# A change to a kernel

A Trainium2 kernel in raw Bass for eight cores. Each change is traced through the code before it is run; then its result is given, and at the end why.

## The inputs

From the reference program:

~~~python
D_MODEL = 1024
BATCH = 8
SEQ = 2048
DEPTH = 1
DELTA_HEAD_DIM = 128
DELTA_WIDTH = D_MODEL // 2
N_DELTA_HEADS = DELTA_WIDTH // DELTA_HEAD_DIM
SHORT_CONV = 5
CHUNK = 64
POOL_WINDOWS = (2, 4, 8, 16)
N_POOL_GROUPS = len(POOL_WINDOWS)
POOL_WIDTH = D_MODEL - DELTA_WIDTH
POOL_GROUP_DIM = POOL_WIDTH // N_POOL_GROUPS
MIX_WIDTH = DELTA_WIDTH + POOL_WIDTH
IN_COLS = 4 * DELTA_WIDTH + 4 * N_DELTA_HEADS + POOL_WIDTH
N_EXPERTS = 16
EC_CAPACITY = 2
EXPERT_FF = 2 * D_MODEL
RMS_EPS = 1e-6
def setup_inputs(seed: int = 0) -> dict:
    key = jax.random.key(seed)
    ks = jax.random.split(key, 20)
    H = N_DELTA_HEADS
    nrm = lambda k, shape, fan_in: jax.random.normal(k, shape, jnp.float32) * (fan_in ** -0.5)
    gain = lambda k, shape: 1.0 + 0.02 * jax.random.normal(k, shape, jnp.float32)
    def dt_bias(k):
        dt = jnp.exp(jax.random.uniform(k, (DEPTH, H), jnp.float32, math.log(1e-3), math.log(1e-1)))
        return dt + jnp.log(-jnp.expm1(-dt))
    return {
        'x': jax.random.normal(ks[0], (BATCH, SEQ, D_MODEL), jnp.float32),
        'norm_mix_w': gain(ks[1], (DEPTH, D_MODEL)),
        'w_in': nrm(ks[2], (DEPTH, D_MODEL, IN_COLS), D_MODEL),
        'conv_w': nrm(ks[3], (DEPTH, SHORT_CONV, 3 * DELTA_WIDTH), SHORT_CONV),
        'a_log_fwd': jnp.log(jax.random.uniform(ks[4], (DEPTH, H), jnp.float32, 1.0, 16.0)),
        'dt_bias_fwd': dt_bias(ks[5]),
        'a_log_bwd': jnp.log(jax.random.uniform(ks[6], (DEPTH, H), jnp.float32, 1.0, 16.0)),
        'dt_bias_bwd': dt_bias(ks[7]),
        'head_norm_w': gain(ks[8], (DEPTH, DELTA_HEAD_DIM)),
        'pool_w': nrm(ks[9], (DEPTH, N_POOL_GROUPS, POOL_GROUP_DIM, POOL_GROUP_DIM), POOL_GROUP_DIM),
        'pool_scale': gain(ks[10], (DEPTH, POOL_WIDTH)),
        'w_out': nrm(ks[11], (DEPTH, MIX_WIDTH, D_MODEL), MIX_WIDTH),
        'norm_ffn_w': gain(ks[12], (DEPTH, D_MODEL)),
        'router_w': nrm(ks[13], (DEPTH, D_MODEL, N_EXPERTS), D_MODEL),
        'expert_w_gate': nrm(ks[14], (DEPTH, N_EXPERTS, D_MODEL, EXPERT_FF), D_MODEL),
        'expert_w_up': nrm(ks[15], (DEPTH, N_EXPERTS, D_MODEL, EXPERT_FF), D_MODEL),
        'expert_w_down': nrm(ks[16], (DEPTH, N_EXPERTS, EXPERT_FF, D_MODEL), EXPERT_FF),
        'norm_final_w': gain(ks[17], (D_MODEL,)),
    }
~~~

## The kernel

This version passes the check below. Parts that the changes do not touch are left out, as marked.

~~~python
import numpy as np
from contextlib import ExitStack
import concourse.bass as bass
import concourse.mybir as mybir
# ... lines 5 to 10 stand in the diff
T = 2048
D = 1024
NTC = 16
H = 4
E = 16
CAP = 256
FF = 2048
# ... lines 18 to 20 left out
K = 1024
def host_consts():
# ... lines 23 to 30 left out
    c["neg_f"] = (-BIG * (f < p)).astype(np.float32)
    c["neg_b"] = (-BIG * (f > p)).astype(np.float32)
    c["str_f"] = (f > p).astype(np.float32)
# ... lines 34 to 39 stand in the diff
        hi = w - lo - 1
# ... lines 41 to 47 left out
CONST_NAMES = ["ident", "ut_f", "ut_b", "sl_f", "sl_b", "neg_f", "neg_b", "str_f", "str_b", "ones"]
# ... lines 49 to 55 left out
dm_mg0 dm_mg1 dm_dv0 dm_dv1 dm_em0 dm_em1 dm_ems0 dm_ems1 dm_kq0 dm_kq1 dm_ak0 dm_ak1 dm_at0 dm_at1
# ... lines 57 to 67 stand in the diff
    def din(name, shape, dt=F32):
        return nc.dram_tensor(name, list(shape), dt, kind="ExternalInput").ap()
    x_d = din("x", [T, D])
# ... lines 71 to 78 left out
    rw_d = din("router_wP", [128, 128])
    wg_d = din("wg", [E, D, FF])
    wu_d = din("wu", [E, D, FF])
# ... lines 82 to 89 stand in the diff
            return es.enter_context(nc.sbuf_tensor(name, list(shape), dt))
        S = {n: es.enter_context(nc.semaphore(n)) for n in SEM_NAMES}
        cst = {n: sb("k_" + n, [128, 128], F32) for n in CONST_NAMES}
# ... lines 93 to 99 stand in the diff
        hnw = sb("hnw_s", [128, 128], F32)
        psc = sb("psc", [128, 4], F32)
        pwb = sb("pwb", [128, 4, 128], BF16)
# ... lines 103 to 105 left out
        small = sb("small", [128, 64], F32)
        gsm = sb("gsm", [128, 16, 8], F32)
        bet = sb("bet", [128, 16, 8], F32)
        nbet = sb("nbet", [128, 16, 8], F32)
        exps = sb("exps", [128, 16, 24], F32)
        prob = sb("prob", [128, 16, 16], F32)
# ... lines 112 to 118 stand in the diff
            for s_ in shape[1:]:
                n *= s_
            nb = n * (4 if dt == F32 else 2)
            assert off % 4 == 0 and off + nb <= ARENA_B, (off, nb)
            v = arena[:, off // 2:(off + nb) // 2]
            if dt == F32:
                v = v.bitcast(F32)
            if len(shape) == 2:
                return v
            if len(shape) == 3:
                return v.rearrange("p (a b) -> p a b", b=shape[2])
            return v.rearrange("p (a b c) -> p a b c", b=shape[2], c=shape[3])
        OFF_A, OFF_B, OFF_C, OFF_D, OFF_E, OFF_F = 0, 64 * K, 96 * K, 128 * K, 144 * K, 160 * K
        ps = [es.enter_context(nc.psum_tensor("ps%d" % i, [128, 512], F32)) for i in range(8)]
        def pf(i):
            return ps[i][:, :]
        def pb16(i):
            return ps[i][:, :].bitcast(BF16)
# ... lines 137 to 142 stand in the diff
        RAWS = [RAW, view(OFF_D, [128, 2056], F32)]
        NWBC1 = view(OFF_A + 32 * K + 17408 + 8224, [128, D], F32)
        SB2 = view(OFF_A + 32 * K + 17408, [128, T + 32], F32)
# ... lines 146 to 154 left out
        XT = [view(OFF_F + i * 4 * K, [128, D], F32) for i in range(2)]
# ... lines 156 to 170 left out
        XIN = [S["x_in%d" % i] for i in range(4)]
# ... lines 172 to 203 left out
        OT = view(OFF_B, [128, 4, T], BF16)
# ... lines 205 to 245 stand in the diff
                if tc >= 2:
                    e.wait_ge(S["nx_xnt"], tc - 1)
                for dc in range(8):
# ... lines 249 to 327 left out
        def pe_delta(e):
# ... lines 329 to 340 left out
            for i in range(NTC):
# ... lines 342 to 370 left out
                for k in range(1, 7):
                    cur, nxt = (k - 1) % 2, k % 2
# ... lines 373 to 433 left out
        def pe_stage3(e):
            e.wait_ge(S["wo_in"], 16)
            for tc in range(-1, NTC + 1):
                t1 = tc + 1
# ... lines 438 to 466 left out
        def pe_topk(e):
# ... lines 468 to 474 left out
            op.then_inc(S["tk_st"], 1)
            e.wait_ge(S["tk_v"], TKV_SEL + 1)
            for tc in range(NTC):
                mms = [(onesb, t2) for t2 in range(tc)] + [(ltb, tc)]
# ... lines 479 to 570 stand in the diff
                    sc = 8 + 3 * (t1 % 2)
                    e.wait_ge(XIN[t1 % 4], 16 * (t1 // 4 + 1))
                    if t1 >= 1:
                        e.wait_ge(S["nx_sq"], t1)
# ... lines 575 to 651 left out
        def act_delta(e):
# ... lines 653 to 656 left out
            for i in range(NTC):
# ... lines 658 to 668 left out
                for k in range(1, 7):
                    nxt = k % 2
# ... lines 671 to 709 left out
        def act_stage3(e):
            for tc in range(NTC + 1):
                if tc < NTC:
                    b = tc % 2
                    sc = 56 + 3 * b
                    e.wait_ge(S["op_h"], 2 * tc + 2)
                    if tc >= 2:
                        e.wait_ge(S["n2_tr"], tc - 1)
# ... lines 718 to 724 stand in the diff
                    if tc >= 2:
                        e.wait_ge(S["rt_lg"], tc - 1)
                    for hb in range(2):
                        e.activation(out=XN2Ts[b][:, hb * 4:(hb + 1) * 4, :], in_=pf(4 + hb).rearrange("p (a b) -> p a b", b=128), func=AF.Copy).then_inc(S["n2_cp"], 1)
                if tc >= 1:
                    t0 = tc - 1
                    e.wait_ge(S["rt_v"], 4 * t0 + 2)
# ... lines 732 to 785 stand in the diff
            e.wait_ge(S["cc_exp"], 1)
            e.tensor_scalar(out=small[:, 0:8], in0=small[:, 0:8], scalar1=-1.0, scalar2=None, op0=ALU.mult).then_inc(S["cc_neg"], 1)
            e.wait_ge(S["nw_in"], 16)
            for tc in range(NTC):
                sc = 8 + 3 * (tc % 2)
# ... lines 791 to 869 left out
        def dve_delta(e):
# ... lines 871 to 873 left out
            for i in range(NTC):
# ... lines 875 to 889 left out
                for k in range(1, 7):
                    cur, nxt = (k - 1) % 2, k % 2
# ... lines 892 to 927 left out
        def dve_outnorm(e):
# ... lines 929 to 931 left out
            for n in range(NTC):
# ... lines 933 to 935 left out
                e.tensor_tensor(out=TMPO[:, :, :], in0=OACC[:, n, :, :], in1=OACC[:, n, :, :], op=ALU.mult).then_inc(S["on_v"], 1)
                e.wait_ge(S["on_v"], v0 + 1)
                e.tensor_reduce(out=small[:, 40:44], in_=TMPO[:, :, :], axis=AX.X, op=ALU.add).then_inc(S["on_v"], 1)
# ... lines 939 to 941 left out
                e.tensor_tensor(out=TMPO[:, :, :], in0=OACC[:, n, :, :], in1=small[:, 48:52].unsqueeze(2).to_broadcast([128, 4, 128]), op=ALU.mult).then_inc(S["on_v"], 1)
                e.wait_ge(S["on_v"], v0 + 4)
                if n > 0:
                    e.wait_ge(S["on_tr"], n)
                e.tensor_tensor(out=OGB[:, :], in0=TMPO[:, :, :].rearrange("p h d -> p (h d)"), in1=ZS[:, n, :], op=ALU.mult).then_inc(S["on_v"], 1)
        def dve_stage3(e):
            e.wait_ge(S["nw_in"], 32)
# ... lines 949 to 965 stand in the diff
                    e.wait_ge(S["rt_lg"], t0 + 1)
                    if t0 > 0:
                        e.wait_ge(S["rt_ex"], t0)
                        e.wait_ge(S["rt_v"], 4 * t0)
                    e.tensor_reduce(out=small[:, 52:53], in_=LG, axis=AX.X, op=ALU.max).then_inc(S["rt_v"], 1)
                    e.wait_ge(S["rt_v"], 4 * t0 + 1)
                    e.tensor_scalar(out=small[:, 53:54], in0=small[:, 52:53], scalar1=-1.0, scalar2=None, op0=ALU.mult).then_inc(S["rt_v"], 1)
                    e.wait_ge(S["rt_ex"], t0 + 1)
                    e.reciprocal(out=small[:, 55:56], in_=small[:, 54:55]).then_inc(S["rt_v"], 1)
                    e.wait_ge(S["rt_v"], 4 * t0 + 3)
# ... lines 976 to 981 stand in the diff
            n = 4
            for rnd in range(CAP // 8):
                e.wait_ge(S["tk_v"], n)
# ... lines 985 to 991 left out
            e.tensor_reduce(out=TH[0:16, :], in_=M8[0:16, :], axis=AX.X, op=ALU.min).then_inc(S["tk_v"], 1)
            n += 1
            e.wait_ge(S["tk_v"], n)
            e.tensor_scalar(out=SELT[0:16, :], in0=PF[0:16, :], scalar1=TH[0:16, 0:1], scalar2=None, op0=ALU.is_ge).then_inc(S["tk_v"], 1)
# ... lines 996 to 998 left out
            e.tensor_copy(out=selb[:, :, :], in_=SV).then_inc(S["tk_v"], 1)
            e.wait_ge(S["tk_pv"], 1)
            e.scalar_tensor_tensor(out=posm[:, :, :], in0=PV, scalar=1.0, in1=sel[:, :, :], op0=ALU.add, op1=ALU.mult).then_inc(S["tk_v"], 1)
# ... lines 1002 to 1036 stand in the diff
            e.dma_start(out=pwb[:, :, :].rearrange("p g d -> p (g d)"), in_=pw_d).then_inc(S["pw_in"], 16)
            e.wait_ge(S["c_in"], 16 * NCONST)
# ... lines 1039 to 1044 stand in the diff
            e.memset(RAW[:, :], 0.0).then_inc(S["raw_zero"], 1)
# ... lines 1046 to 1068 left out
        def pool_delta(e):
# ... lines 1070 to 1077 left out
            for i in range(NTC):
# ... lines 1079 to 1090 left out
                for c in CX:
                    e.wait_ge(S["dm_ak" + c.d], 6 * i + 5)
                    if i > 0:
# ... lines 1094 to 1141 stand in the diff
            e.dma_start(out=iota[:, :], in_=iota_d).then_inc(S["c_in"], 16)
            e.dma_start(out=invc[:, :], in_=invc_d).then_inc(S["c_in"], 16)
            e.dma_start(out=cw[:, :, :].rearrange("p c j -> p (c j)"), in_=cw_d).then_inc(S["c_in"], 16)
            e.dma_start(out=abp[:, :], in_=abp_d).then_inc(S["c_in"], 16)
# ... lines 1146 to 1169 stand in the diff
            @block.tensor
# ... lines 1171 to 1193 left out
            def _(e):
# ... lines 1195 to 1197 left out
                dve_pool(e)
# ... lines 1199 to 1204 stand in the diff
            @block.gpsimd
            def _(e):
                pool_front(e)
                pool_qkv(e)
# ... lines 1209 to 1215 stand in the diff
                sp_all(e)
    return nc
PLV_END = []
for _g in range(4):
# ... lines 1220 to 1225 stand in the diff
    x = f(inputs["x"])
    shared = {
# ... lines 1228 to 1238 left out
        "router_wP": f(np.asarray(inputs["router_w"][0]).reshape(8, 128, 16).transpose(1, 0, 2).reshape(128, 128)),
        "wg": f(inputs["expert_w_gate"][0]),
# ... lines 1241 to 1246 stand in the diff
# ... lines 1247 to 1259 left out
~~~

## The check

Each version is built for the chip and then run in the instruction-level simulator with its race detector on. The run must end, and the outputs must be finite and agree with the reference within bounds. A version can fail by a data race, a semaphore race, a deadlock, NaN or inf, wrong values, a read of memory that it has not written, or a refusal by the build. The simulator fills memory that was never written with NaN and refuses most reads of bytes that still belong to an earlier tile. The race detector takes semaphore waits and drains, with what follows from them, as order. Queue order serves between TensorE's matmuls and transposes, except in the row-tile case below; on another engine it does not order a compute instruction's write after an earlier compute instruction's read, whatever the distance. It also counts as data races, when nothing orders them, two engines on one PSUM bank and 32-partition quadrant, reads included; two matmuls from different row tiles of one tiling mode into one bank and quadrant; and two Pool instructions in which different Q7 cores both read or both write the same 16 partitions, the cores being counted from each operand's start partition. A wait on an engine's compute instruction covers its earlier compute instructions. Most reads of SBUF or PSUM bytes last written under another tensor's name are refused, padding included.

## Change 1, to the kernel above

~~~diff
--- before.py
+++ after.py
@@ -5,6 +5,7 @@
 from concourse.bass_utils import run_bass_kernel_spmd
 F32 = mybir.dt.float32
 BF16 = mybir.dt.bfloat16
+I32 = mybir.dt.int32
 ALU = mybir.AluOpType
 AF = mybir.ActivationFunctionType
 AX = mybir.AxisListType
@@ -34,6 +35,10 @@
     c["str_b"] = (f < p).astype(np.float32)
     c["ones"] = np.ones((128, 128), np.float32)
     c["iota"] = np.tile(np.arange(256, dtype=np.float32)[None, :], (128, 1))
+    tok = np.zeros((128, 16, 2), np.float32)
+    tok[:, :, 0] = 128 * np.arange(16)[None, :]
+    tok[:, :, 1] = np.arange(128)[:, None]
+    c["tok"] = tok.reshape(128, 32)
     invc = np.zeros((128, 4, 16), np.float32)
     for g, w in enumerate((2, 4, 8, 16)):
         lo = w // 2
@@ -57,11 +62,11 @@
 dm_r00 dm_r01 nm_at_mm0 nm_at_mm1 nm_ak_mm0 nm_ak_mm1 nm_at0 nm_at1 nm_ak0 nm_ak1 nm_rv0 nm_rv1 nm_r0 nm_r1
 dk_ek0 dk_ek1 dy_mm0 dy_mm1 dy_cp0 dy_cp1 dp_mm0 dp_mm1 dp_vn0 dp_vn1 do_mm0 do_mm1 ds_s0 ds_s1 ds_b0 ds_b1 do_acc0 do_acc1
 on_v on_rt on_tr on_cp
-wo_in x2_in0 x2_in1 op_mm op_h n2_sq n2_rt n2_v n2_bf n2_tr n2_cp rt_lg rt_v rt_ex
-wgu_in0 wgu_in1 wgu_in2 wgu_in3 wd_in0 wd_in1 wd_in2 wd_in3
+wo_in op_mm op_h n2_sq n2_rt n2_v n2_bf n2_tr n2_cp rt_lg rt_v rt_ex
+wgu_in0 wgu_in1 wgu_in2 wd_in0 wd_in1 wd_in2 pre_done
 tk_tr tk_pf tk_v tk_st tk_sc tk_pv
-e_p1 e_gt e_xg e_pt e_ptc e_h e_sg e_ht e_dn e_yg e_sc e_acv e_tmp e_acp
-fn_nw fn_act fn_v o_st0 o_st1
+st_h0 st_h1 st_h2 st_h3 st_x0 st_x1 tk_val e_oh e_lst e_idx e_rows0 e_rows1 e_tr e_xg e_h e_sg e_ht e_dn e_ys e_yd sc_rows
+fn_nw fn_in0 fn_in1 fn_in2 fn_in3 fn_act fn_v o_st0 o_st1
 """.split()
 def build_nc():
     nc = bass.Bass("TRN2", target_bir_lowering=False)
@@ -82,8 +87,13 @@
     wd_d = din("wd", [E, FF, D])
     cst_d = {n: din("c_" + n, [128, 128]) for n in CONST_NAMES}
     iota_d = din("c_iota", [128, 256])
+    tok_d = din("c_tok", [128, 32])
     invc_d = din("c_invc", [128, 64])
     out_d = nc.dram_tensor("out", [T, D], F32, kind="ExternalOutput").ap()
+    xn_d = nc.dram_tensor("xn_rows", [T, D], BF16).ap()
+    h_d = nc.dram_tensor("h_rows", [T, D], F32).ap()
+    pre_gu = nc.dram_tensor("pre_gu", [max(1, len(PRE)), 128, 2, 8, 1024], BF16).ap()
+    pre_dn = nc.dram_tensor("pre_dn", [max(1, len(PRE)), 128, 8, 1024], BF16).ap()
     es = ExitStack()
     with es:
         def sb(name, shape, dt):
@@ -93,7 +103,12 @@
         identb = sb("identb", [128, 128], BF16)
         onesb = sb("onesb", [128, 128], BF16)
         ltb = sb("ltb", [128, 128], BF16)
-        iota = sb("iota", [128, 256], F32)
+        iotab = sb("iotab", [128, 256], BF16)
+        tok = sb("tok", [128, 32], F32)
+        vals = sb("vals", [128, 16, 16, 5], BF16)
+        idx = sb("idx", [128, 16, 2], I32)
+        gate = sb("gate", [128, 16, 2], F32)
+        idxf = sb("idxf", [128, 2], F32)
         invc = sb("invc", [128, 64], F32)
         cw = sb("cw", [128, 12, 5], F32)
         abp = sb("abp_s", [128, 16], F32)
@@ -112,7 +127,7 @@
         sel = sb("sel", [128, 16, 16], F32)
         selb = sb("selb", [128, 16, 16], BF16)
         posm = sb("posm", [128, 16, 16], F32)
-        ARENA_B = 190 * 1024
+        ARENA_B = 189 * 1024 + 256
         arena = sb("arena", [128, ARENA_B // 2], BF16)
         def view(off, shape, dt):
             n = 1
@@ -137,6 +152,7 @@
         def v4(i):
             return ps[i][:, :].rearrange("p (h c) -> p h c", h=4)
         ident = cst["ident"]
+        iota = view(OFF_C, [128, 256], F32)
         XNT = view(OFF_A, [128, 8, T], BF16)
         WINP = [view(OFF_A + 32 * K + i * 8704, [128, 8, 528], BF16) for i in range(2)]
         RAW = view(OFF_A + 32 * K + 17408, [128, 2056], F32)
@@ -205,41 +221,41 @@
         TMPO = view(OFF_A + 32 * K, [128, 4, 128], F32)
         OGB = view(OFF_A + 34 * K, [128, 512], BF16)
         WOUT = view(OFF_B + 16 * K, [128, 8, D], BF16)
-        HACC = view(OFF_A, [128, NTC, D], F32)
-        XN2 = view(OFF_C, [128, NTC, D], BF16)
-        NWBC2 = view(OFF_D, [128, D], F32)
-        XN2Fs = [view(OFF_D + 4 * K, [128, D], F32), view(OFF_F + 8 * K, [128, D], F32)]
-        XN2Ts = [view(OFF_D + 8 * K, [128, 8, 128], F32), view(OFF_F + 12 * K, [128, 8, 128], F32)]
-        X2IN = [S["x2_in0"], S["x2_in1"]]
-        PF = view(OFF_B, [128, T], F32)
-        WORK = view(OFF_B + 8 * K, [128, T], F32)
-        SELT = view(OFF_B + 16 * K, [128, T], F32)
-        M8 = view(OFF_B + 24 * K, [128, 8], F32)
-        TH = view(OFF_B + 24 * K + 64, [128, 1], F32)
-        slot_off = [OFF_F, OFF_F + 12 * K, OFF_E + 4 * K, OFF_B + 20 * K]
-        NSLOT = 4
-        NPIECE = E * 8
-        WGs = [view(o_, [128, 8, 256], BF16) for o_ in slot_off]
-        WUs = [view(o_ + 4 * K, [128, 8, 256], BF16) for o_ in slot_off]
-        WDs = [view(o_ + 8 * K, [128, 2, D], BF16) for o_ in slot_off]
-        WGU_IN = [S["wgu_in%d" % i] for i in range(4)]
-        WD_IN = [S["wd_in%d" % i] for i in range(4)]
+        HB = [view(OFF_F + i * 4 * K, [128, D], F32) for i in range(4)]
+        NWBC2 = view(OFF_F + 16 * K, [128, D], F32)
+        XB = [view(OFF_F + 20 * K + i * 2 * K, [128, D], BF16) for i in range(2)]
+        XN2Fs = [view(OFF_F + 24 * K, [128, D], F32), view(OFF_D + 8 * K, [128, D], F32)]
+        XN2Ts = [view(OFF_D + i * 4 * K, [128, 8, 128], F32) for i in range(2)]
+        H_ST = [S["st_h%d" % i] for i in range(4)]
+        X_ST = [S["st_x%d" % i] for i in range(2)]
+        PF = view(OFF_F, [128, T], F32)
+        WORK = view(OFF_F + 8 * K, [128, T], F32)
+        SELT = view(OFF_F + 16 * K, [128, T], F32)
+        M8 = view(OFF_F + 24 * K, [128, 8], F32)
+        TH = view(OFF_F + 24 * K + 64, [128, 1], F32)
+        WGU = [view(o_, [128, 2, 8, 1024], BF16) for o_ in (OFF_C, OFF_A, OFF_A + 32 * K)]
+        WDN = [view(o_, [128, 8, D], BF16) for o_ in (OFF_B, OFF_B + 16 * K, OFF_D)]
+        NU = 2 * E
+        WGU_IN = [S["wgu_in%d" % i] for i in range(3)]
+        WDN_IN = [S["wd_in%d" % i] for i in range(3)]
         SV = pf(4)[:, 0:256].rearrange("p (a b) -> p a b", b=16)
         PV = pf(5)[:, 0:256].rearrange("p (a b) -> p a b", b=16)
-        PE_ = view(OFF_B, [128, NTC, 256], BF16)
-        PTE = view(OFF_B + 8 * K, [128, 2, T], BF16)
-        XG = view(OFF_D, [128, 8, 256], BF16)
-        HTT = view(OFF_D + 4 * K, [128, 16, 256], BF16)
-        SGs = [view(OFF_D + 12 * K + i * K, [128, 256], F32) for i in range(2)]
-        TMPS = [view(OFF_B + 16 * K + i * 2 * K, [128, 512], F32) for i in range(2)]
-        YG = view(OFF_E, [128, 2, D], BF16)
-        SBANKS = (6, 7, 0, 1, 2, 3)
+        XROW = [view(OFF_E + i * 4 * K, [128, 2, D], BF16) for i in range(2)]
+        XG = [view(OFF_E + 8 * K + i * 4 * K, [128, 8, 256], BF16) for i in range(2)]
+        OH = view(OFF_F, [128, NTC, 256], BF16)
+        HTT = view(OFF_F + 8 * K, [128, 16, 256], BF16)
+        YS = view(OFF_F + 16 * K, [128, 2, D], F32)
+        SGs = [view(OFF_F + 24 * K + i * K, [128, 256], F32) for i in range(2)]
+        LST = pf(7)[:, 0:16].rearrange("p (j v) -> p j v", v=8)
+        ROWS_IN = [S["e_rows0"], S["e_rows1"]]
         NWF = view(OFF_D, [128, D], F32)
-        OTL = [view(OFF_E + i * 4 * K, [128, D], F32) for i in range(2)]
+        HL = [view(OFF_A + i * 4 * K, [128, D], F32) for i in range(4)]
+        OTL = [view(OFF_A + 16 * K + i * 4 * K, [128, D], F32) for i in range(2)]
+        H_LD = [S["fn_in%d" % i] for i in range(4)]
         OST = [S["o_st0"], S["o_st1"]]
-        NCONST = len(CONST_NAMES) + 7
+        NCONST = len(CONST_NAMES) + 8
         def pe_front(e):
-            e.wait_ge(S["cc_pool"], 6)
+            e.wait_ge(S["cc_pool"], 7)
             e.wait_ge(S["c_in"], 16 * NCONST)
             for tc in range(NTC):
                 e.wait_ge(S["nx_xn"], tc + 1)
@@ -479,92 +495,64 @@
                 for i_, (lh, t2) in enumerate(mms):
                     op = e.matmul(PV[:, tc, :], lh[:, :], selb[:, t2, :], start=(i_ == 0), stop=(i_ == len(mms) - 1))
             op.then_inc(S["tk_pv"], 1)
-        def pe_gather(e, e_):
-            e.wait_ge(S["e_p1"], 16 * (e_ + 1))
-            for dcp in range(4):
-                bank = 6 + dcp % 2
-                if dcp >= 2:
-                    e.wait_ge(S["e_xg"], 4 * e_ + dcp - 1)
-                elif e_ == 1:
-                    e.wait_ge(S["e_xg"], 3 + dcp)
-                elif e_ >= 2:
-                    e.wait_ge(S["e_acv"], 16 * (e_ - 1))
-                    e.wait_ge(S["e_tmp"], 16 * (e_ - 1))
-                for dcl in range(2):
-                    dc = dcp * 2 + dcl
-                    for tc in range(NTC):
-                        op = e.matmul(pf(bank)[:, dcl * 256:(dcl + 1) * 256], XN2[:, tc, dc * 128:(dc + 1) * 128], PE_[:, tc, :], start=(tc == 0), stop=(tc == NTC - 1))
-                op.then_inc(S["e_gt"], 1)
+        def pe_list(e, e_):
+            e.wait_ge(S["e_oh"], 16 * (e_ + 1))
+            if e_ > 0:
+                e.wait_ge(S["e_idx"], 3 * e_)
+            for jc in range(2):
+                for tc in range(NTC):
+                    op = e.matmul(LST[:, jc, 0:5], OH[:, tc, jc * 128:(jc + 1) * 128], vals[:, tc, e_, :], start=(tc == 0), stop=(tc == NTC - 1))
+            op.then_inc(S["e_lst"], 1)
+        def pe_rows(e, e_, jc):
+            e.wait_ge(ROWS_IN[e_ % 2], 32 * (e_ // 2 + 1))
+            if e_ > 0 or jc > 0:
+                e.wait_ge(S["e_xg"], 2 * e_ + jc)
+            for dc in range(8):
+                op = e.transpose(pb16(6)[:, dc * 128:(dc + 1) * 128], XROW[e_ % 2][:, jc, dc * 128:(dc + 1) * 128], identb[:, :])
+            op.then_inc(S["e_tr"], 1)
         def pe_down(e, e_, fc):
-            piece = e_ * 8 + fc // 2
-            sl_ = piece % NSLOT
+            u = 2 * e_ + fc // 8
             e.wait_ge(S["e_ht"], 16 * e_ + fc + 1)
-            if fc % 2 == 0:
-                e.wait_ge(WD_IN[sl_], 16 * (piece // NSLOT + 1))
+            if fc % 8 == 0:
+                e.wait_ge(WDN_IN[u % 3], 16 * (u // 3 + 1))
             if fc == 0 and e_ > 0:
-                e.wait_ge(S["e_acv"], 16 * e_)
-                e.wait_ge(S["e_tmp"], 16 * e_)
+                e.wait_ge(S["e_ys"], 2 * e_)
+                e.wait_ge(S["e_yd"], 2 * e_)
             for jc in range(2):
                 for half in range(2):
-                    op = e.matmul(pf(jc * 2 + half), HTT[:, fc, jc * 128:(jc + 1) * 128], WDs[sl_][:, fc % 2, half * 512:(half + 1) * 512], start=(fc == 0), stop=(fc == 15))
+                    op = e.matmul(pf(jc * 2 + half), HTT[:, fc, jc * 128:(jc + 1) * 128], WDN[u % 3][:, fc % 8, half * 512:(half + 1) * 512], start=(fc == 0), stop=(fc == 15))
             op.then_inc(S["e_dn"], 1)
         def pe_moe(e):
-            e.wait_ge(S["n2_bf"], 16)
-            pe_gather(e, 0)
+            e.wait_ge(S["tk_val"], 7)
+            pe_list(e, 0)
+            pe_list(e, 1)
+            pe_rows(e, 0, 0)
+            pe_rows(e, 0, 1)
             for e_ in range(E):
-                e.wait_ge(S["tk_pv"], 1)
-                if e_ > 0:
-                    e.wait_ge(S["e_ht"], 16 * e_)
-                    e.wait_ge(S["e_p1"], 16 * (e_ + 1))
-                else:
-                    e.wait_ge(S["tk_v"], TKV_POS)
-                for q in range(4):
-                    jc, th = q // 2, q % 2
-                    if q >= 2:
-                        e.wait_ge(S["e_ptc"], 4 * e_ + q - 1)
-                    for t8 in range(8):
-                        tc = th * 8 + t8
-                        op = e.transpose(pb16(4 + q % 2)[:, t8 * 128:(t8 + 1) * 128], PE_[:, tc, jc * 128:(jc + 1) * 128], identb[:, :])
-                    op.then_inc(S["e_pt"], 1)
+                e.wait_ge(S["e_xg"], 2 * e_ + 2)
                 for fc in range(16):
-                    piece = e_ * 8 + fc // 2
-                    sl_ = piece % NSLOT
+                    u = 2 * e_ + fc // 8
                     hb = 4 + fc % 2
-                    if fc == 0:
-                        e.wait_ge(S["e_xg"], 4 * e_ + 4)
-                    if fc < 2:
-                        e.wait_ge(S["e_ptc"], 4 * e_ + 3 + fc)
-                    else:
+                    if 16 * e_ + fc >= 2:
                         e.wait_ge(S["e_ht"], 16 * e_ + fc - 1)
-                    if fc % 2 == 0:
-                        e.wait_ge(WGU_IN[sl_], 32 * (piece // NSLOT + 1))
-                    for wi_, W in enumerate((WGs, WUs)):
+                    if fc % 8 == 0:
+                        e.wait_ge(WGU_IN[u % 3], 32 * (u // 3 + 1))
+                    for gu in range(2):
                         for dc in range(8):
-                            op = e.matmul(pf(hb)[:, wi_ * 256:(wi_ + 1) * 256], W[sl_][:, dc, (fc % 2) * 128:(fc % 2 + 1) * 128], XG[:, dc, :], start=(dc == 0), stop=(dc == 7))
+                            op = e.matmul(pf(hb)[:, gu * 256:(gu + 1) * 256], WGU[u % 3][:, gu, dc, (fc % 8) * 128:(fc % 8 + 1) * 128], XG[e_ % 2][:, dc, :], start=(dc == 0), stop=(dc == 7))
                     op.then_inc(S["e_h"], 1)
                     if fc >= 2:
                         pe_down(e, e_, fc - 2)
+                    if fc == 9 and e_ + 2 < E:
+                        pe_list(e, e_ + 2)
+                    if fc in (11, 13) and e_ + 1 < E:
+                        pe_rows(e, e_ + 1, (fc - 11) // 2)
                 pe_down(e, e_, 14)
                 pe_down(e, e_, 15)
-                if e_ + 1 < E:
-                    pe_gather(e, e_ + 1)
-                e.wait_ge(S["e_yg"], 4 * e_ + 4)
-                e.wait_ge(S["e_ptc"], 4 * e_ + 4)
-                if e_ + 1 < E:
-                    e.wait_ge(S["e_xg"], 4 * (e_ + 1) + 4)
-                for i_ in range(32):
-                    tc, half = i_ // 2, i_ % 2
-                    bank = SBANKS[i_ % 6]
-                    if i_ >= 6:
-                        p = i_ - 6
-                        e.wait_ge(S["e_acv"] if p % 2 == 0 else S["e_tmp"], 16 * e_ + p // 2 + 1)
-                    for jc in range(2):
-                        op = e.matmul(pf(bank), PTE[:, jc, tc * 128:(tc + 1) * 128], YG[:, jc, half * 512:(half + 1) * 512], start=(jc == 0), stop=(jc == 1))
-                    op.then_inc(S["e_sc"], 1)
         def act_front(e):
             e.wait_ge(S["c_in"], 16 * NCONST)
             e.activation(out=small[:, 0:8], in_=abp[:, 0:8], func=AF.Exp).then_inc(S["cc_exp"], 1)
-            e.wait_ge(S["cc_pool"], 6)
+            e.wait_ge(S["cc_pool"], 7)
             for tc in range(-1, NTC):
                 t1 = tc + 1
                 if t1 < NTC:
@@ -718,7 +706,7 @@
                         e.wait_ge(S["n2_bf"], tc - 1)
                         e.wait_ge(S["n2_rt"], tc - 1)
                         e.wait_ge(S["n2_v"], 2 * (tc - 2) + 1)
-                    e.activation(out=XN2Fs[b][:, :], in_=HACC[:, tc, :], func=AF.Square, accum_out=small[:, sc:sc + 1]).then_inc(S["n2_sq"], 1)
+                    e.activation(out=XN2Fs[b][:, :], in_=HB[tc % 4][:, :], func=AF.Square, accum_out=small[:, sc:sc + 1]).then_inc(S["n2_sq"], 1)
                     e.wait_ge(S["n2_sq"], tc + 1)
                     e.activation(out=small[:, sc + 1:sc + 2], in_=small[:, sc:sc + 1], func=AF.Sqrt, bias=epsc[:, :], scale=1.0 / D).then_inc(S["n2_rt"], 1)
                     e.wait_ge(S["n2_tr"], tc + 1)
@@ -732,54 +720,43 @@
                     e.activation(out=prob[:, t0, :], in_=pf(6 + t0 % 2)[:, 0:16], func=AF.Exp, bias=small[:, 53:54], scale=1.0, accum_out=small[:, 54:55]).then_inc(S["rt_ex"], 1)
         def act_topk(e):
             e.wait_ge(S["tk_tr"], 1)
+            for i in range(4):
+                e.wait_ge(H_ST[i], 64)
             for b in range(4):
                 e.activation(out=PF[0:16, b * 512:(b + 1) * 512], in_=pf(b)[0:16, :], func=AF.Copy).then_inc(S["tk_pf"], 1)
             e.wait_ge(S["tk_st"], 1)
             e.activation(out=sel[:, :, :], in_=SV, func=AF.Copy).then_inc(S["tk_sc"], 1)
-        def act_gather(e, e_):
-            for dcp in range(4):
-                e.wait_ge(S["e_gt"], 4 * e_ + dcp + 1)
-                if dcp == 0 and e_ > 0:
-                    e.wait_ge(S["e_h"], 16 * e_)
-                e.activation(out=XG[:, dcp * 2:dcp * 2 + 2, :], in_=pf(6 + dcp % 2).rearrange("p (a b) -> p a b", b=256), func=AF.Copy).then_inc(S["e_xg"], 1)
+        def act_rows(e, e_, jc):
+            e.wait_ge(S["e_tr"], 2 * e_ + jc + 1)
+            if jc == 0 and e_ >= 2:
+                e.wait_ge(S["e_h"], 16 * (e_ - 1))
+            e.activation(out=XG[e_ % 2][:, :, jc * 128:(jc + 1) * 128], in_=pb16(6)[:, 0:1024].rearrange("p (a b) -> p a b", b=128), func=AF.Copy).then_inc(S["e_xg"], 1)
         def act_moe(e):
-            act_gather(e, 0)
+            act_rows(e, 0, 0)
+            act_rows(e, 0, 1)
             for e_ in range(E):
-                for q in range(4):
-                    jc, th = q // 2, q % 2
-                    e.wait_ge(S["e_pt"], 4 * e_ + q + 1)
-                    if q == 0 and e_ > 0:
-                        e.wait_ge(S["e_sc"], 32 * e_)
-                    e.activation(out=PTE[:, jc, th * 1024:(th + 1) * 1024], in_=pb16(4 + q % 2)[:, 0:1024], func=AF.Copy).then_inc(S["e_ptc"], 1)
                 for fc in range(16):
                     e.wait_ge(S["e_h"], 16 * e_ + fc + 1)
                     if 16 * e_ + fc >= 2:
                         e.wait_ge(S["e_ht"], 16 * e_ + fc - 1)
                     e.activation(out=SGs[fc % 2][:, :], in_=pf(4 + fc % 2)[:, 0:256], func=AF.Silu).then_inc(S["e_sg"], 1)
+                    if fc in (11, 13) and e_ + 1 < E:
+                        act_rows(e, e_ + 1, (fc - 11) // 2)
                 e.wait_ge(S["e_dn"], 16 * e_ + 16)
+                e.wait_ge(S["e_idx"], 3 * e_ + 3)
                 if e_ > 0:
-                    e.wait_ge(S["e_sc"], 32 * e_)
+                    e.wait_ge(S["sc_rows"], 32 * e_)
                 for jc in range(2):
-                    for half in range(2):
-                        e.activation(out=YG[:, jc, half * 512:(half + 1) * 512], in_=pf(jc * 2 + half), func=AF.Copy).then_inc(S["e_yg"], 1)
-                if e_ + 1 < E:
-                    act_gather(e, e_ + 1)
-                for j in range(16):
-                    e.wait_ge(S["e_sc"], 32 * e_ + 2 * j + 2)
-                    if 16 * e_ + j >= 2:
-                        e.wait_ge(S["e_acp"], 16 * e_ + j - 1)
-                    e.activation(out=TMPS[j % 2][:, :], in_=pf(SBANKS[(2 * j + 1) % 6]), func=AF.Identity, scale=prob[:, j, e_:e_ + 1]).then_inc(S["e_tmp"], 1)
+                    e.activation(out=YS[:, jc, 0:512], in_=pf(2 * jc), func=AF.Identity, scale=gate[:, e_, jc:jc + 1]).then_inc(S["e_ys"], 1)
         def act_final(e):
-            e.wait_ge(S["e_acv"], 256)
-            e.wait_ge(S["e_acp"], 256)
-            e.wait_ge(S["e_sc"], 512)
             for tc in range(NTC):
+                e.wait_ge(H_LD[tc % 4], 16 * (tc // 4 + 1))
                 if tc >= 2:
                     e.wait_ge(OST[tc % 2], 16 * (tc // 2))
                 if tc >= 1:
                     e.wait_ge(S["fn_act"], 2 * tc)
                     e.wait_ge(S["fn_v"], 2 * tc)
-                e.activation(out=OTL[tc % 2][:, :], in_=HACC[:, tc, :], func=AF.Square, accum_out=small[:, 8:9]).then_inc(S["fn_act"], 1)
+                e.activation(out=OTL[tc % 2][:, :], in_=HL[tc % 4][:, :], func=AF.Square, accum_out=small[:, 8:9]).then_inc(S["fn_act"], 1)
                 e.wait_ge(S["fn_act"], 2 * tc + 1)
                 e.activation(out=small[:, 9:10], in_=small[:, 8:9], func=AF.Sqrt, bias=epsc[:, :], scale=1.0 / D).then_inc(S["fn_act"], 1)
         def dve_front(e):
@@ -949,17 +926,18 @@
             for tc in range(-1, NTC + 1):
                 t1 = tc + 1
                 if t1 < NTC:
-                    e.wait_ge(X2IN[t1 % 2], 16 * (t1 // 2 + 1))
+                    e.wait_ge(XIN[t1 % 4], 64 + 16 * (t1 // 4 + 1))
                     for half in range(2):
+                        hs = slice(half * 512, (half + 1) * 512)
                         e.wait_ge(S["op_mm"], 2 * t1 + half + 1)
-                        e.tensor_tensor(out=HACC[:, t1, half * 512:(half + 1) * 512], in0=pf(2 * (t1 % 2) + half), in1=XT[t1 % 2][:, half * 512:(half + 1) * 512], op=ALU.add).then_inc(S["op_h"], 1)
+                        e.tensor_tensor(out=HB[t1 % 4][:, hs], in0=pf(2 * (t1 % 2) + half), in1=HB[t1 % 4][:, hs], op=ALU.add).then_inc(S["op_h"], 1)
                 if 0 <= tc < NTC:
                     b = tc % 2
                     sc = 56 + 3 * b
                     e.wait_ge(S["n2_rt"], tc + 1)
                     e.reciprocal(out=small[:, sc + 2:sc + 3], in_=small[:, sc + 1:sc + 2]).then_inc(S["n2_v"], 1)
                     e.wait_ge(S["n2_v"], 2 * tc + 1)
-                    e.scalar_tensor_tensor(out=XN2Fs[b][:, :], in0=HACC[:, tc, :], scalar=small[:, sc + 2:sc + 3], in1=NWBC2[:, :], op0=ALU.mult, op1=ALU.mult).then_inc(S["n2_v"], 1)
+                    e.scalar_tensor_tensor(out=XN2Fs[b][:, :], in0=HB[tc % 4][:, :], scalar=small[:, sc + 2:sc + 3], in1=NWBC2[:, :], op0=ALU.mult, op1=ALU.mult).then_inc(S["n2_v"], 1)
                 if tc >= 1:
                     t0 = tc - 1
                     LG = pf(6 + t0 % 2)[:, 0:16]
@@ -976,6 +954,10 @@
                     e.tensor_scalar(out=prob[:, t0, :], in0=prob[:, t0, :], scalar1=small[:, 55:56], scalar2=None, op0=ALU.mult).then_inc(S["rt_v"], 1)
         def dve_topk(e):
             e.wait_ge(S["tk_tr"], 1)
+            for i in range(4):
+                e.wait_ge(H_ST[i], 64)
+            for i in range(2):
+                e.wait_ge(X_ST[i], 128)
             for b in range(4):
                 e.wait_ge(S["tk_pf"], b + 1)
                 e.tensor_copy(out=WORK[0:16, b * 512:(b + 1) * 512], in_=pf(b)[0:16, :]).then_inc(S["tk_v"], 1)
@@ -1002,35 +984,63 @@
             e.wait_ge(S["tk_v"], n + 2)
             e.tensor_scalar(out=posm[:, :, :], in0=posm[:, :, :], scalar1=-1.0, scalar2=None, op0=ALU.add).then_inc(S["tk_v"], 1)
             assert n + 3 == TKV_POS
-        def dve_build(e, e_, tc):
-            e.tensor_scalar(out=PE_[:, tc, :], in0=iota[:, :], scalar1=posm[:, tc, e_:e_ + 1], scalar2=None, op0=ALU.is_equal).then_inc(S["e_p1"], 1)
+        def dve_vals(e):
+            e.wait_ge(S["c_in"], 16 * NCONST)
+            e.wait_ge(S["rt_v"], 64)
+            t3 = tok[:, :].rearrange("p (t k) -> p t k", k=2)
+            for k in range(2):
+                e.tensor_copy(out=vals[:, :, :, k], in_=t3[:, :, k:k + 1].to_broadcast([128, 16, 16])).then_inc(S["tk_val"], 1)
+            e.tensor_copy(out=vals[:, :, :, 2], in_=prob[:, :, :]).then_inc(S["tk_val"], 1)
+            e.wait_ge(S["tk_val"], 3)
+            e.tensor_tensor(out=sel[:, :, :], in0=prob[:, :, :], in1=vals[:, :, :, 2], op=ALU.subtract).then_inc(S["tk_val"], 1)
+            e.wait_ge(S["tk_val"], 4)
+            e.tensor_copy(out=vals[:, :, :, 3], in_=sel[:, :, :]).then_inc(S["tk_val"], 1)
+            e.wait_ge(S["tk_val"], 5)
+            e.tensor_tensor(out=sel[:, :, :], in0=sel[:, :, :], in1=vals[:, :, :, 3], op=ALU.subtract).then_inc(S["tk_val"], 1)
+            e.wait_ge(S["tk_val"], 6)
+            e.tensor_copy(out=vals[:, :, :, 4], in_=sel[:, :, :]).then_inc(S["tk_val"], 1)
+        def dve_onehot(e, e_, tc):
+            e.tensor_scalar(out=OH[:, tc, :], in0=iotab[:, :], scalar1=posm[:, tc, e_:e_ + 1], scalar2=None, op0=ALU.is_equal).then_inc(S["e_oh"], 1)
+        def dve_list(e, e_):
+            e.wait_ge(S["e_lst"], e_ + 1)
+            e.tensor_reduce(out=idxf[:, :], in_=LST[:, :, 0:2], axis=AX.X, op=ALU.add).then_inc(S["e_idx"], 1)
+            e.tensor_reduce(out=gate[:, e_, :], in_=LST[:, :, 2:5], axis=AX.X, op=ALU.add).then_inc(S["e_idx"], 1)
+            e.wait_ge(S["e_idx"], 3 * e_ + 2)
+            e.tensor_copy(out=idx[:, e_, :], in_=idxf[:, :]).then_inc(S["e_idx"], 1)
         def dve_moe(e):
             e.wait_ge(S["tk_v"], TKV_POS)
-            for tc in range(NTC):
-                dve_build(e, 0, tc)
+            for e_ in range(2):
+                if e_ > 0:
+                    e.wait_ge(S["e_lst"], e_)
+                for tc in range(NTC):
+                    dve_onehot(e, e_, tc)
+                dve_list(e, e_)
             for e_ in range(E):
                 for fc in range(16):
                     e.wait_ge(S["e_sg"], 16 * e_ + fc + 1)
                     if fc == 0 and e_ > 0:
                         e.wait_ge(S["e_dn"], 16 * e_)
                     e.tensor_tensor(out=HTT[:, fc, :], in0=SGs[fc % 2][:, :], in1=pf(4 + fc % 2)[:, 256:512], op=ALU.mult).then_inc(S["e_ht"], 1)
-                    if e_ + 1 < E:
-                        if fc == 0:
-                            e.wait_ge(S["e_pt"], 4 * e_ + 4)
-                            e.wait_ge(S["e_gt"], 4 * e_ + 4)
-                        dve_build(e, e_ + 1, fc)
-                for j in range(16):
-                    e.wait_ge(S["e_sc"], 32 * e_ + 2 * j + 1)
-                    if e_ > 0:
-                        e.wait_ge(S["e_acv"], 16 * (e_ - 1) + j + 1)
-                    e.scalar_tensor_tensor(out=HACC[:, j, 0:512], in0=pf(SBANKS[(2 * j) % 6]), scalar=prob[:, j, e_:e_ + 1], in1=HACC[:, j, 0:512], op0=ALU.mult, op1=ALU.add).then_inc(S["e_acv"], 1)
+                    if e_ + 2 < E:
+                        if fc < 8:
+                            if fc == 0:
+                                e.wait_ge(S["e_lst"], e_ + 2)
+                            dve_onehot(e, e_ + 2, 2 * fc)
+                            dve_onehot(e, e_ + 2, 2 * fc + 1)
+                        if fc == 10:
+                            dve_list(e, e_ + 2)
+                e.wait_ge(S["e_dn"], 16 * e_ + 16)
+                if e_ > 0:
+                    e.wait_ge(S["sc_rows"], 32 * e_)
+                for jc in range(2):
+                    e.tensor_scalar(out=YS[:, jc, 512:1024], in0=pf(2 * jc + 1), scalar1=gate[:, e_, jc:jc + 1], scalar2=None, op0=ALU.mult).then_inc(S["e_yd"], 1)
         def dve_final(e):
             e.wait_ge(S["fn_nw"], 16)
             for tc in range(NTC):
                 e.wait_ge(S["fn_act"], 2 * tc + 2)
                 e.reciprocal(out=small[:, 10:11], in_=small[:, 9:10]).then_inc(S["fn_v"], 1)
                 e.wait_ge(S["fn_v"], 2 * tc + 1)
-                e.scalar_tensor_tensor(out=OTL[tc % 2][:, :], in0=HACC[:, tc, :], scalar=small[:, 10:11], in1=NWF[:, :], op0=ALU.mult, op1=ALU.mult).then_inc(S["fn_v"], 1)
+                e.scalar_tensor_tensor(out=OTL[tc % 2][:, :], in0=HL[tc % 4][:, :], scalar=small[:, 10:11], in1=NWF[:, :], op0=ALU.mult, op1=ALU.mult).then_inc(S["fn_v"], 1)
         def pool_load_win(e, slot, col0, ncol):
             e.dma_start(out=WINP[slot][:, :, 0:ncol], in_=win_d.rearrange("(c p) n -> p c n", p=128)[:, :, col0:col0 + ncol]).then_inc(WIN_IN[slot], 16)
         def pool_front(e):
@@ -1039,6 +1049,7 @@
             e.tensor_copy(out=identb[:, :], in_=cst["ident"][:, :]).then_inc(S["cc_pool"], 1)
             e.tensor_copy(out=onesb[:, :], in_=cst["ones"][:, :]).then_inc(S["cc_pool"], 1)
             e.tensor_copy(out=ltb[:, :], in_=cst["sl_b"][:, :]).then_inc(S["cc_pool"], 1)
+            e.tensor_copy(out=iotab[:, :], in_=iota[:, :]).then_inc(S["cc_pool"], 1)
             e.memset(epsc[:, :], EPS).then_inc(S["cc_pool"], 1)
             e.memset(onec[:, :], 1.0).then_inc(S["cc_pool"], 1)
             e.memset(small[:, 8:64], 0.0).then_inc(S["cc_pool"], 1)
@@ -1094,48 +1105,91 @@
                         e.wait_ge(S["nm_rv" + c.d], 6 * i)
                         e.wait_ge(S["nm_r" + c.d], 6 * i)
                     e.tensor_tensor(out=c.RRK[0][:, :, :], in0=c.AK[0][:, :, :], in1=identbc, op=ALU.add).then_inc(S["dm_r0" + c.d], 1)
-        def pool_load_piece(e, pi):
-            e_, pc = pi // 8, pi % 8
-            sl_ = pi % NSLOT
-            f0 = pc * 256
-            e.dma_start(out=WGs[sl_][:, :, :], in_=wg_d[e_].rearrange("(c p) f -> p c f", p=128)[:, :, f0:f0 + 256]).then_inc(WGU_IN[sl_], 16)
-            e.dma_start(out=WUs[sl_][:, :, :], in_=wu_d[e_].rearrange("(c p) f -> p c f", p=128)[:, :, f0:f0 + 256]).then_inc(WGU_IN[sl_], 16)
-            if pi >= NSLOT:
-                e.wait_ge(S["e_dn"], 2 * (pi - NSLOT) + 2)
-            e.dma_start(out=WDs[sl_][:, :, :], in_=wd_d[e_, f0:f0 + 256, :].rearrange("(c p) d -> p c d", p=128)).then_inc(WD_IN[sl_], 16)
+        def src_gu(u, gu):
+            w = wg_d if gu == 0 else wu_d
+            return w[u // 2].rearrange("(c p) f -> p c f", p=128)[:, :, (u % 2) * 1024:(u % 2 + 1) * 1024]
+        def src_dn(u):
+            return wd_d[u // 2, (u % 2) * 1024:(u % 2 + 1) * 1024, :].rearrange("(c p) d -> p c d", p=128)
+        def pool_pre(e, j):
+            u = PRE[j]
+            for gu in range(2):
+                e.dma_start(out=pre_gu[j, :, gu, :, :], in_=src_gu(u, gu)).then_inc(S["pre_done"], 16)
+            e.dma_start(out=pre_dn[j, :, :, :], in_=src_dn(u)).then_inc(S["pre_done"], 16)
+        def load_gu(e, u):
+            if u >= 3:
+                e.wait_ge(S["e_h"], 8 * (u - 3) + 8)
+            if u in PRE:
+                e.dma_start(out=WGU[u % 3][:, :, :, :].rearrange("p g c f -> p (g c f)"), in_=pre_gu[PRE.index(u)].rearrange("p g c f -> p (g c f)")).then_inc(WGU_IN[u % 3], 32)
+            else:
+                for gu in range(2):
+                    e.dma_start(out=WGU[u % 3][:, gu, :, :], in_=src_gu(u, gu)).then_inc(WGU_IN[u % 3], 16)
+        def load_dn(e, u):
+            if u >= 3:
+                e.wait_ge(S["e_dn"], 8 * (u - 3) + 8)
+            if u in PRE:
+                e.dma_start(out=WDN[u % 3][:, :, :].rearrange("p c d -> p (c d)"), in_=pre_dn[PRE.index(u)].rearrange("p c d -> p (c d)")).then_inc(WDN_IN[u % 3], 16)
+            else:
+                e.dma_start(out=WDN[u % 3][:, :, :], in_=src_dn(u)).then_inc(WDN_IN[u % 3], 16)
         def pool_stage3(e):
             e.wait_ge(S["dp_mm0"], 16)
             e.wait_ge(S["dp_mm1"], 16)
             e.wait_ge(S["dm_kq0"], 32)
             e.wait_ge(S["dm_kq1"], 32)
             e.dma_start(out=WOUT[:, :, :], in_=wout_d.rearrange("(c p) n -> p c n", p=128)).then_inc(S["wo_in"], 16)
+            e.wait_ge(S["dk_ek0"], 128)
+            e.wait_ge(S["dk_ek1"], 128)
+            e.wait_ge(S["dy_mm0"], 16)
+            e.wait_ge(S["dy_mm1"], 16)
+            if 0 not in PRE:
+                load_gu(e, 0)
+            e.wait_ge(S["on_v"], 80)
+            e.wait_ge(S["on_tr"], 16)
+            e.wait_ge(S["do_mm0"], 16)
+            e.wait_ge(S["ds_b0"], 16)
+            for u in (1, 2):
+                if u not in PRE:
+                    load_gu(e, u)
             for tc in range(NTC):
                 e.wait_ge(S["n2_v"], 2 * tc + 2)
-                e.tensor_copy(out=XN2[:, tc, :], in_=XN2Fs[tc % 2][:, :]).then_inc(S["n2_bf"], 1)
-        def pool_topk(e):
+                if tc >= 2:
+                    e.wait_ge(X_ST[tc % 2], 16 * (tc // 2))
+                e.tensor_copy(out=XB[tc % 2][:, :], in_=XN2Fs[tc % 2][:, :]).then_inc(S["n2_bf"], 1)
+        def pool_rows_in(e, e_):
+            e.wait_ge(S["e_idx"], 3 * e_ + 3)
+            if e_ >= 2:
+                e.wait_ge(S["e_tr"], 2 * (e_ - 1))
+            for jc in range(2):
+                e.indirect_dma_start(out=XROW[e_ % 2][:, jc, :], out_offset=None, in_=xn_d[:, :], in_offset=bass.IndirectOffsetOnAxis(ap=idx[:, e_, jc:jc + 1], axis=0)).then_inc(ROWS_IN[e_ % 2], 16)
+        def pool_rows_out(e, e_):
+            e.wait_ge(S["e_ys"], 2 * e_ + 2)
+            e.wait_ge(S["e_yd"], 2 * e_ + 2)
+            if e_ > 0:
+                e.wait_ge(S["sc_rows"], 32 * e_)
+            for jc in range(2):
+                e.indirect_dma_start(out=h_d[:, :], out_offset=bass.IndirectOffsetOnAxis(ap=idx[:, e_, jc:jc + 1], axis=0), in_=YS[:, jc, :], in_offset=None, compute_op=ALU.add).then_inc(S["sc_rows"], 16)
+        def pool_moe(e):
+            e.wait_ge(S["op_mm"], 32)
             e.wait_ge(S["rt_lg"], 16)
             e.wait_ge(S["n2_tr"], 16)
             e.wait_ge(S["n2_bf"], 16)
-            e.wait_ge(S["op_mm"], 32)
-            e.wait_ge(S["op_h"], 32)
-            for pi in range(3):
-                pool_load_piece(e, pi)
-            e.wait_ge(S["tk_st"], 1)
-            e.wait_ge(S["tk_v"], TKV_POS)
-            pool_load_piece(e, 3)
-        def pool_moe(e):
-            nxt = NSLOT
+            for u in (0, 1, 2):
+                if u not in PRE:
+                    load_dn(e, u)
+            for i in range(4):
+                e.wait_ge(H_ST[i], 64)
+            for i in range(2):
+                e.wait_ge(X_ST[i], 128)
+            pool_rows_in(e, 0)
+            pool_rows_in(e, 1)
             for e_ in range(E):
-                for fc in range(1, 16, 2):
-                    if nxt < NPIECE:
-                        e.wait_ge(S["e_h"], 2 * (nxt - NSLOT) + 2)
-                        pool_load_piece(e, nxt)
-                        nxt += 1
-                for j in range(16):
-                    e.wait_ge(S["e_tmp"], 16 * e_ + j + 1)
-                    if e_ > 0:
-                        e.wait_ge(S["e_acp"], 16 * (e_ - 1) + j + 1)
-                    e.tensor_tensor(out=HACC[:, j, 512:1024], in0=HACC[:, j, 512:1024], in1=TMPS[j % 2][:, :], op=ALU.add).then_inc(S["e_acp"], 1)
+                for half in range(2):
+                    u = 2 * e_ + half + 3
+                    if u < NU and u not in PRE:
+                        load_gu(e, u)
+                        load_dn(e, u)
+                    if half == 0 and e_ + 2 < E:
+                        pool_rows_in(e, e_ + 2)
+                pool_rows_out(e, e_)
         def sp_all(e):
             for n in CONST_NAMES:
                 e.dma_start(out=cst[n][:, :], in_=cst_d[n]).then_inc(S["c_in"], 16)
@@ -1146,24 +1200,54 @@
             e.dma_start(out=hnw[:, :], in_=hnw_d).then_inc(S["c_in"], 16)
             e.dma_start(out=psc[:, :], in_=psc_d).then_inc(S["c_in"], 16)
             e.dma_start(out=rws[:, :, :].rearrange("p c e -> p (c e)"), in_=rw_d).then_inc(S["c_in"], 16)
+            e.dma_start(out=tok[:, :], in_=tok_d).then_inc(S["c_in"], 16)
             e.dma_start(out=NWBC1[:, :], in_=nw_d[0]).then_inc(S["nw_in"], 16)
-            e.wait_ge(S["cc_pool"], 6)
+            e.wait_ge(S["cc_pool"], 7)
             for tc in range(NTC):
                 if tc >= 4:
                     e.wait_ge(S["nx_xn"], tc - 3)
                 e.dma_start(out=XT4[tc % 4][:, :], in_=x_d[tc * 128:(tc + 1) * 128, :]).then_inc(XIN[tc % 4], 16)
-            e.wait_ge(S["on_v"], 80)
+            e.wait_ge(S["do_acc1"], 80)
+            e.wait_ge(S["ds_b1"], 16)
+            e.wait_ge(S["do_mm1"], 16)
             e.dma_start(out=NWBC2[:, :], in_=nw_d[1]).then_inc(S["nw_in"], 16)
-            for tc in range(NTC):
-                if tc >= 2:
-                    e.wait_ge(S["op_h"], 2 * (tc - 1))
-                e.dma_start(out=XT[tc % 2][:, :], in_=x_d[tc * 128:(tc + 1) * 128, :]).then_inc(X2IN[tc % 2], 16)
+            for tc in range(-1, NTC + 1):
+                t1 = tc + 1
+                if t1 < NTC:
+                    if t1 >= 4:
+                        e.wait_ge(H_ST[t1 % 4], 16 * (t1 // 4))
+                        e.wait_ge(S["n2_v"], 2 * (t1 - 4) + 2)
+                    e.dma_start(out=HB[t1 % 4][:, :], in_=x_d[t1 * 128:(t1 + 1) * 128, :]).then_inc(XIN[t1 % 4], 16)
+                if 0 <= tc < NTC:
+                    e.wait_ge(S["op_h"], 2 * tc + 2)
+                    e.dma_start(out=h_d[tc * 128:(tc + 1) * 128, :], in_=HB[tc % 4][:, :]).then_inc(H_ST[tc % 4], 16)
+                if tc >= 1:
+                    e.wait_ge(S["n2_bf"], tc)
+                    e.dma_start(out=xn_d[(tc - 1) * 128:tc * 128, :], in_=XB[(tc - 1) % 2][:, :]).then_inc(X_ST[(tc - 1) % 2], 16)
+            if PRE:
+                e.wait_ge(S["pre_done"], 48 * len(PRE))
+                e.wait_ge(S["op_mm"], 32)
+                e.wait_ge(S["rt_lg"], 16)
+                e.wait_ge(S["n2_tr"], 16)
+                e.wait_ge(S["n2_bf"], 16)
+                e.wait_ge(S["on_v"], 80)
+            for u in range(NU):
+                if u in PRE:
+                    load_gu(e, u)
+                    load_dn(e, u)
             e.wait_ge(S["e_h"], 256)
-            e.wait_ge(S["e_sc"], 512)
+            e.wait_ge(S["e_dn"], 256)
             e.dma_start(out=NWF[:, :], in_=nw_d[2]).then_inc(S["fn_nw"], 16)
-            for tc in range(NTC):
-                e.wait_ge(S["fn_v"], 2 * tc + 2)
-                e.dma_start(out=out_d[tc * 128:(tc + 1) * 128, :], in_=OTL[tc % 2][:, :]).then_inc(OST[tc % 2], 16)
+            e.wait_ge(S["sc_rows"], 512)
+            for tc in range(-3, NTC):
+                t1 = tc + 3
+                if t1 < NTC:
+                    if t1 >= 4:
+                        e.wait_ge(S["fn_v"], 2 * (t1 - 4) + 2)
+                    e.dma_start(out=HL[t1 % 4][:, :], in_=h_d[t1 * 128:(t1 + 1) * 128, :]).then_inc(H_LD[t1 % 4], 16)
+                if tc >= 0:
+                    e.wait_ge(S["fn_v"], 2 * tc + 2)
+                    e.dma_start(out=out_d[tc * 128:(tc + 1) * 128, :], in_=OTL[tc % 2][:, :]).then_inc(OST[tc % 2], 16)
             e.wait_ge(OST[0], 128)
             e.wait_ge(OST[1], 128)
         with nc.Block() as block:
@@ -1199,6 +1283,7 @@
                 dve_delta(e)
                 dve_outnorm(e)
                 dve_stage3(e)
+                dve_vals(e)
                 dve_topk(e)
                 dve_moe(e)
                 dve_final(e)
@@ -1209,7 +1294,6 @@
                 pool_zpool(e)
                 pool_delta(e)
                 pool_stage3(e)
-                pool_topk(e)
                 pool_moe(e)
             @block.sync
             def _(e):
@@ -1220,6 +1304,7 @@
     PLV_END.append((PLV_END[-1] if PLV_END else 0) + (_g + 1) + 3 + (2 if _g > 0 else 0))
 TKV_SEL = 4 + 2 * (CAP // 8) - 1 + 2
 TKV_POS = TKV_SEL + 3
+PRE = []
 def make_in_maps(inputs):
     c = host_consts()
     f = lambda a: np.ascontiguousarray(np.asarray(a, dtype=np.float32))
@@ -1241,6 +1326,7 @@
         "wu": f(inputs["expert_w_up"][0]),
         "wd": f(inputs["expert_w_down"][0]),
         "c_iota": c["iota"],
+        "c_tok": c["tok"],
         "c_invc": c["invc"],
     }
     for n in CONST_NAMES:
~~~

### Trace

1. Hunks in order.
 - I32, `c["tok"]` [128,32], and new semaphore names; x2_in*, e_p1, e_acv and others go.
 - DRAM scratch `xn_rows`, `h_rows`, `pre_gu`, `pre_dn`.
 - SBUF: iota becomes a view at OFF_C; iotab, tok, vals, idx, gate, idxf are new; the arena shrinks to 189.25 KiB.
 - Views: HB/NWBC2/XB/XN2Fs at OFF_F and OFF_D, PF/WORK/SELT at OFF_F, WGU in A and C, WDN in B and D, OH/HTT/YS/SGs at OFF_F, LST in bank 7. NCONST becomes +8, cc_pool 7.
 - PE: pe_list, pe_rows, pe_down, new moe loop.
 - ACT and DVE: HB replaces HACC; rows, YS, vals, onehot, list.
 - Pool: weight units, gather, scatter-add. SP: h/xn stores and final reload. `PRE = []`.

2. Constants. Added c_in loads are iota, invc, cw, abp, hnw, psc, rws, tok: 8, matching `len(CONST_NAMES) + 8`. cc_pool gains the iotab copy: identb, onesb, ltb, iotab, epsc, onec, small = 7, matching every printed wait. Is iota overwritten before Pool reads it? pe_front and SP's x loads wait for 7. Values 0..255 are exact in bf16. Waits in unprinted lines cannot be checked.

3. Space, in bytes. Named tensors: cst 5120, three bf16 constants 768, invc 256, cw 240, abp 64, hnw 512, psc 16, pwb 1024, small 256, gsm/bet/nbet 1536, exps 1536, prob 1024, sel 1024, selb 512, posm 1024, and about 520 for rws and the columns: about 15432. New: 512+128+2560+128+128+8 = 3464. Arena 193792. The sum is about 212690 against about 208 KiB. It fits narrowly, some rounding included; the columns' declarations are unprinted. The highest printed view ends at 188 KiB.

4. Stage 3 on SP. XIN each hold 64 after 16 tiles, so DVE's `64 + 16 * (t1 // 4 + 1)` gives 80 for t1=0 and 128 for t1=15. HB reuse at t1=4: `H_ST[0]` 16 (stored at tc=0) and n2_v 2, which follows n2_rt and so the ACT Square. At tc=16 SP stores xn tile 15 after n2_bf 16. H_ST ends at 64, X_ST at 128. Can it hang? SP at tc needs n2_bf tc; Pool tile tc-1 needs n2_v 2 * tc, which rests on HB loads that SP issued earlier, and X_ST of tile tc-3, issued earlier too. No cycle.
 
5. Early reuse of OFF_F by SP after `do_acc1` 80, ds_b1, do_mm1 instead of on_v 80; and `load_gu(e, 0)` into OFF_C after dk_ek 128 and dy_mm 16. The views living there and the increments of these counters stand in left-out lines, so neither can be confirmed; nothing printed contradicts them. TMPO and OGB in OFF_A are covered by on_v 80 and on_tr 16.

6. Top-k region. PF covers HB[0..1]; is a DVE read of HB still open when ACT writes? ACT earlier waited `rt_v` 62, which DVE posts after its n2_v for tile 15. SELT covers NWBC2 and XB: DVE waits X_ST 128, which follows n2_bf 16 and so n2_v 32. This also orders DVE's own reads of NWBC2.

7. dve_vals. Increments: 2 token copies, prob copy 3, subtract 4, copy 5, subtract 6, copy 7; each dependent step has its wait, and PE waits 7. Multiples of 128 up to 1920 and 0..127 are exact in bf16, and three bf16 parts restore the gate. sel as scratch is rewritten by ACT only after tk_st; DVE's tk_v increments come after the vals work, though the PE wait in front of tk_st is unprinted.

8. List. pe_list(0) needs e_oh 16; pe_list(1) needs 32 and e_idx 3. DVE posts 16, list(0), waits e_lst 1, posts 16 more. In expert e, fc 0..7 post 16 for e+2, after e_lst e+2, so OH is free. PE at fc=9 waits 16(e+3), met at fc 7. dve_list at fc=10 waits e_lst e+3. Last trip e=13 gives e_idx 48. idxf rewritten after its read by tensor_copy: e_lst e+1 follows PE's wait e_idx 3e. The jc=1 `start` in bank 7 clears only bits; jc=0 has finished, so its data stays.

9. Rows. rows_in(2) waits e_tr 2, so XROW[0] is free. ROWS_IN[0] reaches 32, then 64 for expert 2; the second pair starts only after PE passed the first wait. pe_rows for jc=1 needs e_xg 2e+3 during expert e, posted by ACT at fc=11. XG[0] rewritten for expert 2 waits e_h 16. The transposes fill 1024 bf16, one bank. Logit reads of banks 6 and 7 ended before tk_val 7.

10. Experts. Unit u=3 waits e_h 8 and e_dn 8, the last uses of unit 0; PE waits `32 * (u // 3 + 1)` = 64. u=31: e_h 232, and slot 1 reaches 352. Casting loads are issued by Pool, which the Trainium skill's DMA page requires for a dtype cast. Queue cycle on Pool? At e=0: e_h 8, e_dn 8, rows_in(2) on e_idx 9 (DVE fc=10), e_h 16, e_dn 16, then e_ys 2 and e_yd 2. Expert 1 needs units 2 and 3, already issued; expert 2 needs 4 and 5, the latter waiting only e_h 24 and e_dn 24. It advances.

11. YS and banks 0..3. ACT reads banks 0 and 2, DVE banks 1 and 3: no shared bank. PE's next start waits e_ys and e_yd 2e. YS is rewritten after sc_rows 32e. gate: ACT waits e_idx 3e+3; DVE itself waited 3e+2.

12. Scatter-add. Experts are serialised by `sc_rows` 32e. The two jc DMAs of one expert overlap in time on h_d. The DMA page warns that unordered accumulates to the same bytes lose additions. Do they share rows? Each selected token has one posm, hence one slot, so the 256 indices are distinct and the halves disjoint. H_ST 64 orders the base rows. A detector that charged the whole of h_d to each would object; the actual rows do not collide.

13. Final. HL and OTL lie over WGU[1]; SP waits e_h 256. NWF lies over WDN[2]; e_dn 256. h_d is read after sc_rows 512. HL reload at t1=4 waits fn_v 2, after ACT's and DVE's reads; SP issues load 3 with store 0, load 4 after. No hang.

14. Weighing: no fault follows from printed lines. The riskiest new access is the pair of concurrent scatter-adds into h_d, closed by distinct indices and by `e.wait_ge(S["sc_rows"], 32 * e_)` between experts. Remaining doubt lies in the unprinted delta layout and the narrow space margin. A pass is the forecast.

Verdict before the run: it passes the check (chance of passing: 73 in 100).

### Result

The version passed the check.

## Why change 1 passed

A near version failed with a data race:

~~~text
RaceCondition: Single-core race (core 0)
WRITE(arena) without proper synchronization with prior op READ(arena) which is Pool instruction #263, but this WRITE is only synchronized with Pool instructions through #261. The current op is SDMA packets on SWDGE queue 0 (qPoolDynamic) engines 0,1,2,3,4,5,6,7,8,9,10,11,12,13,14,15 (#15 on engine 0).
Prior Instruction I-21443 :  PL TensorCopy out=[dt.bfloat16@arena_set+93184:[[96896, 128], [1, 1024]]] in=[dt.float32@arena_set+34816:[[48448, 128], [1, 1024]]]  update:S[n2_bf]++1
[cut]
~~~

From that version to this one (the hunks that bear on the fault; 7 others are left out):

~~~diff
--- before.py
+++ after.py
@@ -1165,4 +1171,6 @@
             e.wait_ge(S["op_mm"], 32)
             e.wait_ge(S["rt_lg"], 16)
+            e.wait_ge(S["n2_tr"], 16)
+            e.wait_ge(S["n2_bf"], 16)
             for u in (0, 1, 2):
                 if u not in PRE:
~~~

The place that decides is the first group of `load_dn` calls in `pool_moe`. `WDN[2]` lies at `OFF_D`, 16 KiB long, so `load_dn(e, 2)` writes over both `XN2Ts` and `XN2Fs[1]` (`OFF_D + 8 * K`). Pool's own `XB` copy of tile 15 reads `XN2Fs[1]` just before. Pool issues both, but a DMA's writes are not held by an earlier compute instruction's reads. `e.wait_ge(S["n2_bf"], 16)` orders them.

The near version lacked that line. In its message the input offset is 34816 × 4 = 139264 bytes, or 136 KiB, which is `XN2Fs[1]`. The output is 93184 × 2 = 186368 bytes, or 182 KiB, which is `XB[1]`. The write is on `qPoolDynamic`, and of the loads that Pool issues after that copy `load_dn(e, 2)` is the first to reach those bytes. The limit of #261 fits the code: ACT's tile 15 waited only `n2_bf` 14, so through that chain `rt_lg` 16 covers tiles 0 to 13. Tile 14 reads `XN2Fs[0]`, so #263 is tile 15. The removed `pool_topk` held the same `n2_bf` 16 wait before its loads.

The rule comes from the check, which takes semaphore waits and drains, with what follows from them, as order: queue order on Pool does not place a DMA's write after an earlier compute instruction's read. The message shows it applied to this pair.

On a chip. No chip run of this version is shown, and a pass in the simulator leaves that open.

The trace in hindsight. The forecast was right. Not one step is false. No step decided the near version's hazard, though. Step 10 traced only reloads from u=3 on, and step 6 met `n2_bf` 16 only through `X_ST`. The first `load_dn` calls, for units 0 to 2, of which only unit 2 covers `XN2Fs[1]`, were never walked with the four waits in front of them, and step 14 named the scatter-adds as riskiest instead. Recounts hold: 64 and 128 in step 4, `rt_v` 62, `e_idx` 48, `e_h` 232, 352, and 212688 bytes against about 208 KiB. Step 5, and parts of steps 2, 3 and 7, rested on left-out lines. The pass settles for the checker the space margin, the reuse after the delta stage and the concurrent scatter-adds.

To carry over. When a change lays a DMA-loaded buffer over a tile that the same engine has just read, look for a wait on that read's final semaphore count before the load is issued. When a block is removed, check that each of its waits that the new loads still need reappears in front of them or follows from another wait there.
